# A change to a kernel

A Trainium2 kernel in Tile. Each change is traced through the code before it is run; then its result is given, and at the end why.

## The inputs

From the reference program:

~~~python
D_MODEL = 1024
BATCH = 1
SEQ = 512
DEPTH = 1
MIX_WIDTH = D_MODEL
NSA_WIDTH = MIX_WIDTH // 2
NSA_HEAD_DIM = 64
NSA_HEADS = NSA_WIDTH // NSA_HEAD_DIM
NSA_KV_HEADS = 2
NSA_GROUP = NSA_HEADS // NSA_KV_HEADS
NSA_KV_WIDTH = NSA_KV_HEADS * NSA_HEAD_DIM
CMP_STRIDE = 16
CMP_BLOCK = 2 * CMP_STRIDE
CMP_HIDDEN = 4 * NSA_HEAD_DIM
SEL_BLOCK = 64
N_SELECT = 16
WINDOW = 512
Q_BLOCK = 128
FORCED_SCORE = 1.0e4
MLSTM_WIDTH = MIX_WIDTH - NSA_WIDTH
MLSTM_HEADS = 4
MLSTM_V_DIM = MLSTM_WIDTH // MLSTM_HEADS
MLSTM_QK_DIM = MLSTM_V_DIM // 2
MLSTM_QK_WIDTH = MLSTM_HEADS * MLSTM_QK_DIM
MLSTM_CHUNK = 64
CONV_WIDTH = 4
REL_BUCKETS = 32
REL_MAX_DISTANCE = 128
MEM_TOKENS = 256
XATTN_HEADS = 4
XATTN_HEAD_DIM = D_MODEL // XATTN_HEADS
D_FF = -(-8 * D_MODEL // (3 * 256)) * 256
NORM_EPS = 1e-6
NEG_INF = -1.0e30
IN_WIDTH = sum(IN_SIZES)
IN_OFFSETS = tuple(int(o) for o in np.cumsum(IN_SIZES)[:-1])
DEPTH_2 = 2
N_A = DEPTH_2 // 2
N_B = DEPTH_2 - N_A
N_HEADS = 16
def setup_inputs(seed=0):
    out = dict(first_inputs(seed))
    for name, value in second_inputs(seed + 1).items():
        if name != "x":
            out[name + "_2"] = value
    return out
def setup_inputs(seed=0):
    import zlib
    import numpy as np
    out = dict(_drawn_inputs(seed))
    spreads = {}
    factors = {'cmp_pos_k': 8.0,
     'cmp_pos_v': 6.615,
     'conv_b': 5.522,
     'mlstm_norm': 3.57,
     'mix_norm_post': 3.404,
     'xattn_norm_pre': 4.263,
     'mem_norm': 2.747,
     'xattn_norm_post': 4.194,
     'ffn_norm_pre': 3.757,
     'ffn_norm_post': 5.925,
     'ffn1_norm_2': 8.0,
     'mix_norm_2': 8.0,
     'ffn2_norm_2': 8.0,
     'conv_b_pw1_2': 59.51,
     'conv_b_dw_2': 53.205,
     'conv_ln_g_2': 45.592,
     'conv_ln_b_2': 64.0,
     'conv_b_pw2_2': 61.584,
     'kv_norm_2': 26.468,
     'final_norm_2': 8.698}
    for name, (base, spread) in spreads.items():
        noise = np.random.default_rng([zlib.crc32(name.encode()), seed]).standard_normal(out[name].shape)
        drawn = base * np.exp(spread * noise) if base else spread * noise
        out[name] = __import__('jax').numpy.asarray(drawn.astype(out[name].dtype))
    for name, factor in factors.items():
        out[name] = (out[name] * factor).astype(out[name].dtype)
    return out
~~~

## The kernel

This version passes the check below. Parts that the changes do not touch are left out, as marked.

~~~python
import math
from contextlib import ExitStack
import numpy as np
import concourse.bass as bass
import concourse.tile as tile
from concourse import mybir
from concourse._compat import with_exitstack
F32 = mybir.dt.float32
F32R = mybir.dt.float32r
AF = mybir.ActivationFunctionType
ALU = mybir.AluOpType
P = 128
S = 512
D = 1024
KT = D // P
NT = S // P
DFF = 2816
FT = DFF // P
FH = FT // 2
MEM = 256
NEG = -1.0e30
FLOOR = 1.0e29
NSA_H = 8
BUCKETS = 32
CMP_N = 31
BW = 640
WB = (3, 4)
LAG = 3
XORDER = "Q0 Q1 Q2 P3 Q3 P4 S0 P5 S1 V0 Q4 Q5 P6 S2 V1 Q6 P7 Q7 S3 V2 V3"
WHOLE = slice(0, S)
HALVES = (slice(0, S // 2), slice(S // 2, S))
VECS = [
    ("mix_norm_pre", 8), ("mix_norm_post", 8), ("xattn_norm_pre", 8), ("mem_norm", 8),
    ("xattn_norm_post", 8), ("ffn_norm_pre", 8), ("ffn_norm_post", 8),
    ("ffn1_norm_0", 8), ("ffn1_norm_1", 8), ("mix_norm_0", 8), ("mix_norm_1", 8),
# ... lines 36 to 44 left out
VW = _o
@with_exitstack
def kernel_body(ctx: ExitStack, tc: tile.TileContext, t: dict, out: bass.AP, stop=None):
    nc = tc.nc
    const = ctx.enter_context(tc.tile_pool(name="const", bufs=1))
    act_p = ctx.enter_context(tc.tile_pool(name="act_p", bufs=1))
    wp = ctx.enter_context(tc.tile_pool(name="wp", bufs=3))
    dramp = ctx.enter_context(tc.tile_pool(name="dramp", bufs=1, space=bass.MemoryType.DRAM))
    uid = [0]
    def nm(s):
        uid[0] += 1
        return f"{s}_{uid[0]}"
    psum = ctx.enter_context(tc.tile_pool(name="psum", bufs=1, space=bass.MemoryType.PSUM))
    banks = {"mm": 2, "sc": 3, "tr": 2, "po": 1}
    turn = {"mm": ["mm", "tr", "mm", "tr", "po"], "at": ["sc"]}
    def ps_tile(tag):
        return psum.tile([P, 512], F32, tag=tag, bufs=banks[tag], name=nm(tag))
    def next_tile(kind):
        turn[kind].append(turn[kind].pop(0))
        return ps_tile(turn[kind][-1])
    def mm_tile():
        return next_tile("mm")
    def at_tile():
        return next_tile("at")
    def f32(ap):
        return ap.bitcast(F32)
    nhalf = const.tile([P, 4], F32, name="nhalf")
    nc.gpsimd.memset(nhalf, -0.5)
    nc.scalar.activation(const.tile([P, 4], F32, name="warm0"), nhalf, AF.Copy)
    vec = const.tile([P, VW], F32, name="vec")
    nc.scalar.dma_start(vec, t["vecs"])
    def load_x():
        xa = act_p.tile([P, KT, S], F32, name=nm("x"), tag="x")
        return xa, [xa[:, j] for j in range(KT)]
# ... lines 79 to 81 left out
    for j in range(KT):
        nc.sync.dma_start(x[j], t["xT"][j * P : (j + 1) * P, :])
        if j == KT - 2:
            w_next.append(wp.tile([P, D], F32, tag="wraw", bufs=WB[0], name="w_next"))
            nc.sync.dma_start(w_next[0], t["w_in_f"][1])
        if j == 0:
            w_first = wp.tile([P, D], F32, tag="wraw", bufs=WB[0], name="w_first")
# ... lines 89 to 91 left out
    ident = const.tile([P, P], F32, name="ident")
    nc.sync.dma_start(ident, t["ident"])
    tri = const.tile([P, P], F32, name="tri")
    nc.sync.dma_start(tri, t["tri"])
    t_strict = const.tile([P, P], F32, name="t_strict")
    nc.sync.dma_start(t_strict, t["tri_strict"])
    ones = const.tile([P, P], F32, name="ones")
    nc.vector.memset(ones, 1.0)
    def v(name, j):
        o = VOFF[name] + j
        return vec[:, o : o + 1]
# ... lines 103 to 116 left out
    def load_w(ap, width, raw=None, pieces=1, hp=1):
        if raw is None:
            raw = wp.tile([P, width], F32, tag="wraw", bufs=WB[0], name=nm("wraw"))
            nc.sync.dma_start(raw, ap)
        hi = wp.tile([P, width], F32R, tag="whi", bufs=WB[1], name=nm("whi"))
        lo = wp.tile([P, width], F32R, tag="wlo", bufs=WB[1], name=nm("wlo"))
        split(raw, hi, lo, pieces=pieces, hp=hp)
        return hi, lo
    def mm3(ps, lh, ll, rh, rl, start, stop):
        nc.tensor.matmul(ps, lh, rh, start=start, stop=False)
        nc.tensor.matmul(ps, lh, rl, start=False, stop=False)
        nc.tensor.matmul(ps, ll, rh, start=False, stop=stop)
    chain = []
    pe_order = ExitStack()
    def tick():
        if chain:
            chain[0][0] -= 1
            if chain[0][0] == 0:
                chain.pop(0)[1]()
    def order_pe():
        pe_order.enter_context(tc.manual_schedule(engines={mybir.EngineType.PE}))
    def free_pe():
        while chain:
            chain.pop(0)[1]()
        pe_order.close()
    def proj(ps, w, xs, ts=WHOLE):
        projs([(ps, w)], xs, ts)
    def projs(sets, xs, ts):
        for k in range(KT):
            sl = slice(k * P, (k + 1) * P)
            for ps, (hi, lo) in sets:
                mm3(ps[:, ts], hi[:, sl], lo[:, sl], xs[k][0][:, ts], xs[k][1][:, ts], k == 0, k == KT - 1)
                tick()
    def square_acc(src, j, state, ts=WHOLE, apart=False, eng=nc.gpsimd):
        if j == KT - 1 and apart:
            if "last" not in state:
                state["last"] = act_p.tile([P, S], F32, tag="sqlast", name=nm("sqlast"))
            nc.scalar.activation(state["last"][:, ts], src[:, ts], AF.Square)
            return
        sq = act_p.tile([P, S], F32, tag="sq", bufs=2, name=nm("sq"))
        nc.scalar.activation(sq[:, ts], src[:, ts], AF.Square)
        if j == 0:
            state["first"] = sq
        elif j == 1:
            state["acc"] = act_p.tile([P, S], F32, tag="sqacc", name=nm("sqacc"))
            eng.tensor_tensor(state["acc"][:, ts], state["first"][:, ts], sq[:, ts], ALU.add)
        else:
            eng.tensor_tensor(state["acc"][:, ts], state["acc"][:, ts], sq[:, ts], ALU.add)
    def inv_rms(state, eps=1e-6, ts=WHOLE, psum_only=False):
        if not state:
            for j in range(KT):
                square_acc(x[j], j, state, eng=nc.vector)
        sums = rms_sums(state, eps, ts)
        rt, pb = rms_rows(sums, ts)
        if psum_only:
            return rt, pb
        rb = act_p.tile([P, S], F32, tag="rb", bufs=2, name=nm("rb"))[:, : ts.stop - ts.start]
        nc.vector.tensor_copy(rb, pb)
        return rt, rb
    def rms_sums(state, eps, ts):
        n = (ts.stop - ts.start) // P
        pr = at_tile()
        accs = [state[k] for k in ("acc", "last") if k in state]
        for a, acc in enumerate(accs):
            for i in range(n):
                c = ts.start + i * P
                nc.tensor.matmul(pr[:, 4 * a + i : 4 * a + i + 1], acc[:, c : c + P], ones[:, 0:1], start=True, stop=True)
        ms = act_p.tile([P, 4], F32, tag="ms", bufs=2, name=nm("ms"))
        nc.vector.tensor_scalar(ms[:, :n], pr[:, :n], 1.0 / D, eps, ALU.mult, ALU.add)
        if len(accs) == 2:
            nc.vector.scalar_tensor_tensor(ms[:, :n], pr[:, 4 : 4 + n], 1.0 / D, ms[:, :n], ALU.mult, ALU.add)
        rt = act_p.tile([P, 4], F32, tag="rt", bufs=3, name=nm("rt"))
        nc.gpsimd.tensor_tensor(rt[:, :n], ms[:, :n], nhalf[:, :n], ALU.pow)
        return rt
    def rms_rows(rt, ts):
        n = (ts.stop - ts.start) // P
        pb = at_tile()
        for i in range(n):
            nc.tensor.transpose(pb[:, i * P : (i + 1) * P], rt[:, i : i + 1].to_broadcast([P, P]), ident)
        return rt, pb[:, : n * P]
    def split_x(j, gname):
        h = act_p.tile([P, S], F32R, tag=f"xh{j}", name=nm(f"xh{j}"))
        lo = act_p.tile([P, S], F32R, tag=f"xl{j}", name=nm(f"xl{j}"))
        split(x[j], h, lo, v(gname, j))
        return h, lo
    def post_norm_add(y, state, nxt):
        st2, xs = {}, []
        for j in range(KT):
            xs.append([act_p.tile([P, S], F32R, tag=f"x{q}{j}", name=nm(f"x{q}{j}")) for q in "hl"])
        def step(ts):
            sums = []
            def finish():
                _, rb = rms_rows(sums[0], ts)
                with tc.manual_schedule(engines={mybir.EngineType.DVE}):
                    for i in range(KT + LAG):
                        if i < KT:
                            nc.vector.tensor_tensor(y[i][:, ts], y[i][:, ts], rb, ALU.mult)
                            nc.gpsimd.tensor_tensor(x[i][:, ts], x[i][:, ts], y[i][:, ts], ALU.add)
                        if i >= LAG:
                            j = i - LAG
                            split(x[j][:, ts], xs[j][0][:, ts], xs[j][1][:, ts], v(nxt, j))
            chain.append([5, lambda: sums.append(rms_sums(state, 1e-6, ts))])
            chain.append([5, finish])
        return xs, st2, step
    def ffn(fp, xs, st, wg, wu, wd, out_cb, head=0, tail=0, step=None):
        r = []
        def up(p, pg, pu):
            if not r:
                r.append(inv_rms(st)[1])
            rb = r[0]
            gr = fp.tile([P, S], F32, tag="gr", bufs=2, name=nm("gr"))
            nc.vector.tensor_tensor(gr, pg, rb, ALU.mult)
            nc.scalar.activation(gr, gr, AF.Silu)
            su = fp.tile([P, S], F32, tag="su", bufs=2, name=nm("su"))
            nc.vector.tensor_tensor(su, pu, rb, ALU.mult)
            nc.vector.tensor_tensor(su, su, gr, ALU.mult)
            hh = fp.tile([P, S], F32R, tag=f"hh{p}", name=nm("hh"))
            hl = fp.tile([P, S], F32R, tag=f"hl{p}", name=nm("hl"))
            split(su, hh, hl)
            return hh, hl
        def down(half, n, ws, pd, h, ts=WHOLE):
            for k in range(FH):
                hi, lo = ws[k // 6]
                sl = slice(k % 6 * P, (k % 6 + 1) * P)
                mm3(pd[:, ts], hi[:, sl], lo[:, sl], h[k][0][:, ts], h[k][1][:, ts], k == 0, k == FH - 1)
                tick()
        for half in range(2):
            h = []
            nh = 0 if half else head
            ws = [[load_w(w[n], D, pieces=4) for w in (wg, wu)] for n in range(nh)]
            pss = [(mm_tile(), at_tile()) for n in range(nh)]
            for ts in HALVES:
                for n in range(nh):
                    projs(list(zip(pss[n], ws[n])), xs, ts)
            free_pe()
            for p in range(FH):
                n = half * FH + p
                if p < nh:
                    pg, pu = pss[p]
                else:
                    g = load_w(wg[n], D)
                    u = load_w(wu[n], D)
                    pg = mm_tile()
                    proj(pg, g, xs)
                    pu = at_tile()
                    proj(pu, u, xs)
                h.append(up(p, pg, pu))
            def load_down(n):
                return [load_w(wd[half, n][:, a * P : b * P], (b - a) * P) for a, b in ((0, 6), (6, FH))]
            nt = tail if half else 0
            for n in range(KT - nt):
                pd = mm_tile() if n % 2 else at_tile()
                down(half, n, load_down(n), pd, h)
                out_cb(half, n, pd, WHOLE)
            ws = {n: load_down(n) for n in range(KT - nt, KT)}
            pds = {n: mm_tile() if n % 2 else at_tile() for n in ws}
            if nt:
                order_pe()
            for ts in HALVES:
                for n in ws:
                    down(half, n, ws[n], pds[n], h, ts)
                    out_cb(half, n, pds[n], ts)
                if nt and step:
                    step(ts)
    def linear_out(xs, w, cb, tail=0, step=None):
        for n in range(KT - tail):
            wt = load_w(w[n], D)
            ps = mm_tile() if n % 2 else at_tile()
            proj(ps, wt, xs)
            cb(n, ps, WHOLE)
        ws = {n: load_w(w[n], D) for n in range(KT - tail, KT)}
        pss = {n: mm_tile() if n % 2 else at_tile() for n in ws}
        if tail:
            order_pe()
        for ts in HALVES:
            for n in ws:
                proj(pss[n], ws[n], xs, ts)
                cb(n, pss[n], ts)
            if step:
                step(ts)
    def dump():
        for j in range(KT):
            nc.sync.dma_start(out[j * P : (j + 1) * P, :], x[j])
    def open_pool(name, side, **kw):
        st_ = ExitStack()
        return st_, st_.enter_context(tc.tile_pool(name=name, bufs=1, side=side, **kw))
    raw0 = []
    xs, st = [], {}
    for j in range(KT):
        xs.append(split_x(j, "mix_norm_pre"))
        if j == 0:
            raw0.append(load_w(None, D, w_first, 2, 2))
    yn_s, yn = open_pool("yn", "left")
    ml_s, mp = open_pool("ml", "left")
    na_s, na = open_pool("na", "right")
    cmp_s, cq = open_pool("cq", "right")
    def feat(i):
        w = raw0.pop() if raw0 else load_w(t["w_in_f"][i], D, w_next.pop() if w_next else None, 2, 2)
        ps = mm_tile()
        proj(ps, w, xs)
        return ps
    cmpx = {}
    first = [feat(0), feat(1)]
    wide = load_w(t["w_in_f"][2], D)
    with tc.issue_after(last_hi[0].ins):
        for j in range(KT):
            square_acc(x[j], j, st, apart=True, eng=nc.vector)
    bq = cq
    relb = bq.tile([BUCKETS + 1, NSA_H], F32, name="relb")
    nc.vector.memset(relb[BUCKETS : BUCKETS + 1, :], NEG)
    nc.sync.dma_start(relb[0:BUCKETS, :], t["rel_bias_T"])
    onehot = bq.tile([P, 1024], F32, tag="Xh", name="onehot")[0 : BUCKETS + 1, 0:BW]
    nc.sync.dma_start(onehot, t["onehot"])
    flip = bq.tile([P, 2, 64], F32, tag="hidT", name="flip").rearrange("p a b -> p (a b)")
    nc.sync.dma_start(flip, t["flip"])
    urow = bq.tile([P, 1024], F32, tag="Xl", name="urow")[0:NSA_H, 0:BW]
    for c in range(2):
        pb = at_tile()
        sl = slice(c * 320, (c + 1) * 320)
        nc.tensor.matmul(pb[:NSA_H, :320], relb, onehot[:, sl], start=True, stop=True)
        nc.scalar.activation(urow[:, sl], pb[:NSA_H, :320], AF.Copy)
    uscr = dramp.tile([NSA_H, BW], F32, name="uscr")
    nc.scalar.dma_start(uscr, urow)
    got = []
    order_pe()
    chain.append([3, lambda: got.append(rms_sums(st, 1e-6, WHOLE))])
    chain.append([5, lambda: got.append(rms_rows(got[0], WHOLE)[1])])
    raw0.append(wide)
# ... lines 345 to 349 left out
    rb = act_p.tile([P, S], F32, tag="rb", bufs=2, name=nm("rb"))
    nc.vector.tensor_copy(rb, got[1])
    for ps, nme in zip(first, ("kc", "vc")):
        X = cq.tile([P, 2, 544], F32, name=f"X{nme}")
# ... lines 354 to 360 left out
    gsum = mp.tile([P, S], F32, name="gsum")
    nc.vector.tensor_tensor(gsum, ps, rb, ALU.mult)
    gsig = cq.tile([32, S], F32, name="gsig")
    nc.scalar.activation(gsig, gsum[0:32], AF.Sigmoid)
    _, T = load_x()
    def bias_tile(h):
        b = uscr[h : h + 1, 0:1]
        tf = mp.tile([P, 516], F32, tag=f"smo{h % 4}", name=nm("tf"))[:, :S]
        nc.scalar.dma_start(tf, bass.AP(tensor=b.tensor, offset=b.offset, ap=[[1, P], [1, S]]))
        pf = at_tile()
        nc.tensor.matmul(pf, flip, tf, start=True, stop=True)
        nc.scalar.activation(T[h], pf, AF.Copy, scale=-1.0)
    kz = {}
    for bi, br in enumerate(("slc", "win")):
        ps = feat(3 + bi) if bi else raw4
        for kv in range(2):
            z = na.tile([P, S], F32, name=f"kz_{br}{kv}")
# ... lines 378 to 382 left out
    kcz = na.tile([P, P], F32, name="kcz")
    nc.gpsimd.memset(kcz, 0.0)
    vbd = na.tile([P, P], F32, name="vbd")
    nc.gpsimd.memset(vbd, 0.0)
    w2 = cq.tile([P, 2, 2, P], F32, name="w2")
    nc.sync.dma_start(w2, t["cmp_w2"])
    def cmp_hidden(which, nme):
        X = cmpx[nme]
        Xp = cq.tile([P, 16, 2, 32], F32, tag="Xp", name=nm("Xp"))
# ... lines 392 to 397 left out
        Xh = cq.tile([P, 16, 64], F32R, tag="Xh", name=nm("Xh"))
        Xl = cq.tile([P, 16, 64], F32R, tag="Xl", name=nm("Xl"))
        split(Xp.rearrange("p a b c -> p a (b c)"), Xh, Xl)
        ph = at_tile()
        for c in range(4):
            hi, lo = load_w(t["cmp_w1"][which, c], 1024)
# ... lines 404 to 409 left out
    def cmp_out(which, ph):
        hid = cq.tile([64, 256], F32, tag="hid", name=nm("hid"))
        nc.scalar.activation(hid, ph[:64, :256], AF.Silu)
        pt = at_tile()
        for i in range(2):
            nc.tensor.transpose(pt[:, i * 64 : (i + 1) * 64], hid[:, i * P : (i + 1) * P], ident[0:64, 0:64])
        hidT = cq.tile([P, 2, 64], F32, tag="hidT", name=nm("hidT"))
        nc.vector.tensor_copy(hidT, pt[:, 0:128].rearrange("p (i c) -> p i c", i=2))
        pc = at_tile()
        if which == 0:
            for i in range(2):
# ... lines 421 to 431 left out
    for p in range(4):
        ps = feat(5 + p)
        q = na.tile([P, S], F32, name=f"qn{p}")
# ... lines 435 to 440 left out
    ig = act_p.tile([P, S], F32, tag="sq", bufs=2, name="ig")[0:4]
    fg = act_p.tile([P, S], F32, tag="sq", bufs=2, name="fg")[0:4]
# ... lines 443 to 445 left out
    ab = act_p.tile([P, S], F32, tag="sqacc", name="ab")[0:4]
# ... lines 447 to 450 left out
    Fc = act_p.tile([P, S], F32, tag="rb", bufs=2, name="Fc")[0:4]
    nc.vector.tensor_tensor_scan(Fc, ones[0:4, 0:1].to_broadcast([4, S]), fg, 0.0, ALU.mult, ALU.add)
    nc.vector.tensor_tensor(ig, ig, Fc, ALU.subtract)
    nM = act_p.tile([P, S], F32, tag="sqlast", name="nM")
# ... lines 455 to 457 left out
    nc.vector.tensor_tensor(fg, nM[0:4], Fc, ALU.subtract)
    pg = at_tile()
    for i in range(NT):
        nc.tensor.transpose(pg[:, i * 8 : i * 8 + 4], ig[:, i * P : (i + 1) * P], ident[0:4, 0:4])
        nc.tensor.transpose(pg[:, i * 8 + 4 : i * 8 + 8], fg[:, i * P : (i + 1) * P], ident[0:4, 0:4])
    Gt = mp.tile([P, NT, 4], F32, name="Gt")
    emt = mp.tile([P, NT, 4], F32, name="emt")
# ... lines 465 to 467 left out
    gtok = na.tile([P, NT, 24], F32, name="gtok")
    pg = at_tile()
    for i in range(NT):
        nc.tensor.transpose(pg[:, i * 32 : i * 32 + 24], gsig[0:24, i * P : (i + 1) * P], ident[0:24, 0:24])
    nc.vector.tensor_copy(gtok, pg[:, 0:128].rearrange("p (i c) -> p i c", i=4)[:, :, 0:24])
    def token_tiles(chunks, wd, xs_, ntok, cb, ws=None):
        per = 1024 // wd
        ws = ws or [load_w(c, 1024) for c in chunks]
        for i in range(ntok):
            ps = mm_tile()
            ts_ = slice(i * P, (i + 1) * P)
            for k in range(KT):
                hi, lo = ws[k // per]
                sl = slice((k % per) * wd, (k % per + 1) * wd)
                mm3(ps[:, :wd], xs_[k][0][:, ts_], xs_[k][1][:, ts_], hi[:, sl], lo[:, sl], k == 0, k == KT - 1)
                tick()
            cb(i, ps[:, :wd])
    vnsa = na.tile([P, NT, 256], F32, name="vnsa")
# ... lines 486 to 489 left out
    nw_s, nw = open_pool("nw", "right")
    ymix = []
    turn["mm"] = ["mm"]
    Pc = [nw.tile([P, P], F32, name=f"Pc{i}") for i in range(NT)]
    for i in range(NT):
        nc.gpsimd.memset(Pc[i], 0.0)
    def coef(sums, h, br, floor):
        sc = nw.tile([P, NT], F32, tag="coef", bufs=4, name=nm("coef"))
        if floor:
            nc.vector.tensor_scalar(sums, sums, 1e-30, None, ALU.max)
        nc.vector.reciprocal(sc, sums)
        nc.vector.tensor_tensor(sc, sc, gtok[:, :, 3 * h + br], ALU.mult)
        return sc
    def softmax_rows(ps, bias, ptile, sm, masked):
        nmx = nw.tile([P, 1], F32, tag="nmx", bufs=8, name=nm("nmx"))
        nc.vector.tensor_tensor_reduce(masked, ps, bias, 1.0, FLOOR, ALU.add, ALU.min, nmx)
        nc.scalar.activation(ptile, masked, AF.Exp, bias=nmx, scale=-1.0, accum_out=sm)
    def nsa_cmp(p):
        heads = (p, 4 + p)
        cs_ = [nw.tile([P, NT], F32, tag=f"cs{hx}", bufs=2, name=nm("cs")) for hx in range(2)]
        for i in range(NT):
# ... lines 511 to 513 left out
            for hx, h in enumerate(heads):
                c0 = 415 - 128 * i
                msk = nw.tile([P, 32], F32, tag="cmsk", bufs=4, name=nm("cmsk"))
# ... lines 517 to 523 left out
    def nsa_cmp_out(p):
        po = ps_tile("po")
        ptc = ps_tile("tr")
        for i in range(NT):
            nc.tensor.transpose(ptc[:, i * P : (i + 1) * P], Pc[i], ident)
        PcT = nw.tile([P, S], F32, tag="PcT", name=nm("PcT"))
        nc.vector.tensor_copy(PcT, ptc)
        nc.tensor.matmul(po, vbd, PcT, start=True, stop=False)
        return po
    def nsa_scores(p, bi, hx):
        br, h = ("slc", "win")[bi], p + 4 * hx
        sums = nw.tile([P, NT], F32, tag="sums", bufs=4, name=nm("sums"))
        Ps = []
        for i in range(NT):
            L = (i + 1) * P
            sc = ps_tile("sc")
            nc.tensor.matmul(sc[:, :L], qn[p][:, i * P : (i + 1) * P], kz[br, hx][:, :L], start=True, stop=True)
            pt_ = nw.tile([P, L], F32, tag=f"P{i}", bufs=3, name=nm("P"))
# ... lines 542 to 547 left out
    def nsa_transpose(hx, Ps):
        pt = nw.tile([P, 1280], F32, tag=f"PT{hx}", name=nm("PT"))
# ... lines 550 to 563 left out
    def nsa_values(po, bi, PT):
        o = 0
        for j in range(NT):
            n = S - j * P
            for hx in range(2):
                c0 = bi * 128 + hx * 64
                nc.tensor.matmul(po[64 * hx : 64 * hx + 64, j * P :], vnsa[:, j, c0 : c0 + 64],
                                 PT[hx][:, o : o + n], start=False, stop=bi == 1 and j == NT - 1)
            o += n
    units = [(p, bi, hx) for p in range(4) for bi in range(2) for hx in range(2)]
    live, PT, po = {}, {}, None
    nsa_cmp(0)
    for u in range(len(units) + 1):
        if u < len(units):
            live[u] = nsa_scores(*units[u])
        if u:
# ... lines 580 to 583 left out
            if hx == 1:
                nsa_values(po, bi, PT)
                if bi == 1:
                    yh = yn.tile([P, S], F32R, name=f"ynh{p}")
                    yl = yn.tile([P, S], F32R, name=f"ynl{p}")
                    split(po, yh, yl)
                    ymix.append((yh, yl))
            elif bi == 1 and p < 3:
                nsa_cmp(p + 1)
    qkm = []
    for c in range(4):
        ps = feat(9 + c)
        u = mp.tile([P, 516], F32, tag="smo3", name=nm("cu"))[:, : 3 + S]
        nc.gpsimd.memset(u[:, 0:3], 0.0)
        nc.vector.tensor_tensor(u[:, 3:], ps, rb, ALU.mult)
        a = mp.tile([P, 516], F32, tag=f"smo{c % 2}", name=nm("ca"))[:, :S]
# ... lines 600 to 603 left out
        if c < 2:
            zs = []
            for hf in range(2):
                z = mp.tile([P, S], F32, name=f"qm{c}{hf}")
# ... lines 608 to 612 left out
        else:
            z = mp.tile([P, S], F32, name=f"km{c}")
            nc.scalar.activation(z, a, AF.Silu, bias=v("conv_b", c))
            qkm.append(z)
    vml = mp.tile([P, NT, 4, 130], F32, name="vml")
    nc.gpsimd.memset(vml[:, :, :, 128:130], 1.0)
    for g in range(2):
        token_tiles([t["w_in_mv"][g, c] for c in range(2)], 256, xs, NT,
                    lambda i, ps, g=g: nc.scalar.activation(
                        vml[:, i, 2 * g : 2 * g + 2, 0:128], ps.rearrange("p (h d) -> p h d", h=2), AF.Copy,
                        scale=rt[:, i : i + 1]))
    smo = []
    for h in range(4):
        ps = feat(13 + h)
        z = mp.tile([P, 516], F32, tag=f"smo{h}", name=nm("smo"))[:, :S]
        nc.vector.tensor_tensor(z, ps, rb, ALU.mult)
        smo.append(z)
    nw_s.close()
    na_s.close()
    kv_s, kvm = open_pool("kvm", "right")
    kmem = [kvm.tile([P, MEM], F32, name=f"kmem{n}") for n in range(KT)]
    vmem = [kvm.tile([P, D], F32, name=f"vmem{i}") for i in range(2)]
    mm_s, mq = open_pool("mq", "right")
    mst, ms_ = {}, []
    for c in range(2):
        mraw = wp.tile([P, 4, MEM], F32, tag="wraw", bufs=WB[0], name=nm("memT"))
        nc.sync.dma_start(mraw, t["memT"][c].rearrange("p (k s) -> p k s", k=4))
        for k in range(4):
            j = 4 * c + k
            if j % 2 == 0:
                h2 = act_p.tile([P, 2, MEM], F32R, tag=f"xh{j // 2}", name=nm("memh"))
                l2 = act_p.tile([P, 2, MEM], F32R, tag=f"xl{j // 2}", name=nm("meml"))
            h, lo = h2[:, j % 2], l2[:, j % 2]
            split(mraw[:, k], h, lo, v("mem_norm", j))
            square_acc(mraw[:, k], j, mst, slice(0, MEM))
            ms_.append((h, lo))
    mrt, mrb = inv_rms(mst, ts=slice(0, MEM))
    lp_s, lp = open_pool("lp", "left")
    selh = lp.tile([P, 4, P], F32, name="selh")
    nc.gpsimd.memset(selh, 0.0)
    nc.scalar.dma_start(selh[0:4], t["selh"])
    for hp in range(2):
        As = {}
        for h in (2 * hp, 2 * hp + 1):
            pb = ps_tile("tr")
            nc.tensor.matmul(pb, selh[:, h], nM, start=True, stop=True)
            Mb = lp.tile([P, NT, P], F32, tag="Mb", name=nm("Mb"))
            pbv = pb.rearrange("p (i c) -> p i c", i=4)
            nc.vector.tensor_tensor(Mb, pbv, tri.unsqueeze(1).to_broadcast([P, NT, P]), ALU.add)
            for j in range(NT):
                n = S - j * P
                sc = ps_tile("sc")
                nc.tensor.matmul(sc[:, :n], qkm[2 + hp][:, j * P : (j + 1) * P], qkm[hp][h % 2][:, j * P :],
                                 start=True, stop=True)
                W = lp.tile([P, n], F32, tag=f"Wm{h % 2}{j}", name=nm("Wm"))
                nc.scalar.activation(W[:, 0:P], Mb[:, j], AF.Exp, bias=Gt[:, j, h : h + 1])
                if n > P:
                    nc.scalar.activation(W[:, P:], pb[:, (j + 1) * P :], AF.Exp, bias=Gt[:, j, h : h + 1])
                nc.vector.scalar_tensor_tensor(W, sc[:, :n], 0.125, W, ALU.mult, ALU.mult)
                As[h, j] = W
        yt = lp.tile([P, NT, 2, P], F32, tag="yt", name=nm("yt"))
        for i in range(NT):
            pn = ps_tile("sc").rearrange("p (h d) -> p h d", h=2)
            for hx in range(2):
                h = 2 * hp + hx
                for j in range(i + 1):
                    nc.tensor.matmul(pn[:, hx, 0:130], As[h, j][:, (i - j) * P : (i - j + 1) * P], vml[:, j, h],
                                     start=j == 0, stop=j == i)
            dn = lp.tile([P, 2], F32, tag="dn", bufs=4, name=nm("dn"))
            sq_ = lp.tile([P, 2], F32, tag="sqs", bufs=4, name=nm("sqs"))
            nsq = lp.tile([P, P], F32, tag="nsq", bufs=2, name=nm("nsq"))
            nc.scalar.activation(dn, pn[:, :, 128], AF.Abs)
            for hx in range(2):
                nc.scalar.activation(nsq, pn[:, hx, 0:P], AF.Square, accum_out=sq_[:, hx : hx + 1])
            nc.vector.tensor_tensor(dn, dn, emt[:, i, 2 * hp : 2 * hp + 2], ALU.max)
            nc.vector.scalar_tensor_tensor(dn, dn, 1e-6, dn, ALU.mult, ALU.mult)
            nc.vector.scalar_tensor_tensor(dn, sq_, 1.0 / 128, dn, ALU.mult, ALU.add)
            nc.gpsimd.tensor_tensor(dn, dn, nhalf[:, 0:2], ALU.pow)
            for hx in range(2):
                nc.vector.tensor_scalar(yt[:, i, hx], pn[:, hx, 0:P], dn[:, hx : hx + 1], None, ALU.mult)
        for hx in range(2):
            h = 2 * hp + hx
            nc.scalar.activation(smo[h], smo[h], AF.Sigmoid)
            tr = ps_tile("tr")
            for i in range(NT):
                nc.tensor.transpose(tr[:, i * P : (i + 1) * P], yt[:, i, hx], ident)
            nc.vector.tensor_tensor(smo[h], smo[h], tr, ALU.mult)
            yh = act_p.tile([P, S], F32R, tag=f"xh{4 + h}", name=nm("yh"))
            yl = act_p.tile([P, S], F32R, tag=f"xl{4 + h}", name=nm("yl"))
            split(smo[h], yh, yl, v("mlstm_norm", h))
            ymix.append((yh, yl))
    lp_s.close()
    ml_s.close()
    def mem_keys(n):
        w = load_w(t["w_xk"][n], D)
        ps = mm_tile()
        proj(ps, w, ms_, slice(0, MEM))
        nc.vector.tensor_tensor(kmem[n], ps[:, :MEM], mrb, ALU.mult)
    def mem_values(g, ws=None):
        token_tiles([t["w_xv"][g, c] for c in range(2)], 256, ms_, 2,
                    lambda i, ps: nc.scalar.activation(vmem[i][:, g * 256 : (g + 1) * 256], ps, AF.Copy,
                                                       scale=mrt[:, i : i + 1]), ws)
    for n in range(KT):
        mem_keys(n)
    for g in range(2):
        mem_values(g)
    xa, x = load_x()
    for j in range(KT):
        nc.sync.dma_start(x[j], t["xT"][j * P : (j + 1) * P, :])
    yp_s, yp = open_pool("yp", "left")
    y = [yp.tile([P, S], F32, name=f"y{j}") for j in range(KT)]
    yst = {}
    def y_cb(gname):
        def cb(n, ps, ts):
            square_acc(ps, n, yst, ts, True)
            nc.scalar.activation(y[n][:, ts], ps[:, ts], AF.Copy, scale=v(gname, n))
        return cb
    xs, st, norm = None, None, None
    def mix_step(ts):
        nonlocal xs, st, norm
        if norm is None:
            xs, st, norm = post_norm_add(y, yst, "xattn_norm_pre")
        norm(ts)
        mem_values(2 if ts == HALVES[0] else 3)
    linear_out(ymix, t["w_out"], y_cb("mix_norm_post"), 2, mix_step)
    yp_s.close()
    yn_s.close()
    mm_s.close()
    turn.update(mm=["mm", "tr"], at=["sc", "sc", "sc", "po"])
    if stop == "mix":
        dump()
        kv_s.close()
        return
    xp_s, xp = open_pool("xp", "left")
    qp_s, qp = open_pool("qp", "right")
    oh = []
    def x_proj(n):
        if n < head:
            ps = pss[n]
        else:
            wt = load_w(t["w_xq"][n], D)
            ps = mm_tile() if n % 2 else at_tile()
            proj(ps, wt, xs)
        return ps
    def x_query(n, ps):
        d = n % 2
        qf = qp.tile([P, S], F32, tag="qf", bufs=2, name=nm("qf"))
        nc.vector.scalar_tensor_tensor(qf, ps, 1.0 / 16.0, rb, ALU.mult, ALU.mult)
        h = qp.tile([P, S], F32R, tag=f"qxh{d}", bufs=2, name=nm("qxh"))
        lo = qp.tile([P, S], F32R, tag=f"qxl{d}", bufs=2, name=nm("qxl"))
        split(qf, h, lo)
        qx[n] = (h, lo)
    def x_scores(hd):
        km2, prs = [], []
        for d in range(2):
            h = qp.tile([P, MEM], F32R, tag=f"kh{d}", bufs=2, name=nm("kh"))
            lo = qp.tile([P, MEM], F32R, tag=f"kl{d}", bufs=2, name=nm("kl"))
            split(kmem[2 * hd + d], h, lo)
            km2.append((h, lo))
        for i in range(NT):
            sc = mm_tile()
            for d in range(2):
                q_, k_ = qx[2 * hd + d], km2[d]
                sl = slice(i * P, (i + 1) * P)
                mm3(sc[:, :MEM], q_[0][:, sl], q_[1][:, sl], k_[0], k_[1], d == 0, d == 1)
            st_ = qp.tile([P, 4], F32, tag="xst", bufs=8, name=nm("xst"))
            nc.vector.tensor_reduce(st_[:, 0:1], sc[:, :MEM], mybir.AxisListType.X, ALU.max, negate=True)
            pr = qp.tile([P, MEM], F32, tag="xpr", bufs=8, name=nm("xpr"))
            nc.scalar.activation(pr, sc[:, :MEM], AF.Exp, bias=st_[:, 0:1], accum_out=st_[:, 1:2])
            nc.vector.reciprocal(st_[:, 2:3], st_[:, 1:2])
            nc.gpsimd.tensor_scalar(pr, pr, st_[:, 2:3], 1.0, ALU.mult, ALU.mult)
            prs.append(pr)
        return prs
    def x_values(hd, prs):
        vs_ = []
        for m in range(2):
            h = qp.tile([P, 256], F32R, tag=f"vh{m}", name=nm("vh"))
            lo = qp.tile([P, 256], F32R, tag=f"vl{m}", name=nm("vl"))
            split(vmem[m][:, hd * 256 : hd * 256 + 256], h, lo)
            vs_.append((h, lo))
        pT = []
        for m in range(2):
            tr = at_tile()
            for i in range(NT):
                nc.tensor.transpose(tr[:, i * P : (i + 1) * P], prs[i][:, m * P : (m + 1) * P], ident)
            h = qp.tile([P, S], F32R, tag=f"pTh{m}", name=nm("pTh"))
            lo = qp.tile([P, S], F32R, tag=f"pTl{m}", name=nm("pTl"))
            split(tr, h, lo)
            pT.append((h, lo))
        for d in range(2):
            f = 2 * hd + d
            ps = mm_tile()
            for m in range(2):
                vh, vl = vs_[m]
                mm3(ps, vh[:, d * P : d * P + P], vl[:, d * P : d * P + P], pT[m][0], pT[m][1], m == 0, m == 1)
            h = xp.tile([P, S], F32R, name=f"oh{f}")
            lo = xp.tile([P, S], F32R, name=f"ol{f}")
            split(ps, h, lo)
            oh.append((h, lo))
    qx = {}
    head = 3
    ws = [load_w(t["w_xq"][n], D, pieces=4) for n in range(head)]
    pss = [mm_tile() if n % 2 else at_tile() for n in range(head)]
    for ts in HALVES:
        projs(list(zip(pss, ws)), xs, ts)
    free_pe()
    _, rb = inv_rms(st)
    prs = {}
    for step in XORDER.split():
        k, n = step[0], int(step[1:])
        if k == "P":
            pss[n:] = [x_proj(n)]
        elif k == "Q":
            x_query(n, pss[n])
        elif k == "S":
            prs[n] = x_scores(n)
        else:
            x_values(n, prs[n])
    qp_s.close()
    yp_s, yp = open_pool("yp2", "right")
    y = [yp.tile([P, S], F32, name=f"yx{j}") for j in range(KT)]
    yst = {}
    xs, st, step = post_norm_add(y, yst, "ffn_norm_pre")
    linear_out(oh, t["w_xo"], y_cb("xattn_norm_post"), 3, step)
    xp_s.close()
    yp_s.close()
    kv_s.close()
    if stop == "xattn":
        dump()
        return
    fs = ExitStack()
    fp = fs.enter_context(tc.tile_pool(name="fp", bufs=1))
    y = [fp.tile([P, S], F32, name=f"yf{j}") for j in range(KT)]
    yst = {}
    def ff_cb(half, n, ps, ts):
        if half == 0:
            nc.scalar.activation(y[n], ps, AF.Copy)
        else:
            nc.vector.tensor_tensor(y[n][:, ts], y[n][:, ts], ps[:, ts], ALU.add)
            square_acc(y[n], n, yst, ts, True)
            nc.scalar.activation(y[n][:, ts], y[n][:, ts], AF.Copy, scale=v("ffn_norm_post", n))
    xs2, st2, step = post_norm_add(y, yst, "ffn1_norm_0")
    ffn(fp, xs, st, t["wg0"], t["wu0"], t["wd0"], ff_cb, 2, 2, step)
    xs, st = xs2, st2
    fs.close()
    if stop == "ffn":
        dump()
        return
    last_add = [None]
    def half_ffn(xs, st, idx, nxt, head=0, tail=0, step=None, ap=False):
        st2, xs2 = {}, []
        def cb(half, n, ps, ts):
            last_add[0] = nc.vector.scalar_tensor_tensor(x[n][:, ts], ps[:, ts], 0.5, x[n][:, ts], ALU.mult, ALU.add)
            if half == 1:
                if nxt is not None:
                    xs2.append(split_x(n, nxt))
                square_acc(x[n], n, st2, ts, ap)
        with tc.tile_pool(name=f"fp{idx}", bufs=1) as fp:
            ffn(fp, xs, st, t[f"wg{idx}"], t[f"wu{idx}"], t[f"wd{idx}"], cb, head, tail,
                step and (lambda ts: step(st2, ts)))
        return xs2, st2
    xs, st = half_ffn(xs, st, 1, "mix_norm_0", head=2)
    if stop == "f1":
        dump()
        return
    rt, rb = inv_rms(st)
    cs = ExitStack()
    cp = cs.enter_context(tc.tile_pool(name="cp", bufs=1))
    conv = []
    macc = cp.tile([P, S], F32, name="macc")
    lst = {}
    dmask = cp.tile([P, 32], F32, name="dmask")
    nc.scalar.dma_start(dmask, t["dmask"])
    wtap = cp.tile([P, KT * 32], F32, name="wtap")
    nc.scalar.dma_start(wtap, t["w_tap"])
    G = 5
    def gate(j, pg, pa, gl, ts):
        gt = cp.tile([P, S], F32, tag="gt", bufs=2, name=nm("gt"))[:, ts]
        nc.vector.tensor_tensor(gt, pg[:, ts], rb[:, ts], ALU.mult)
        nc.scalar.activation(gt, gt, AF.Sigmoid, bias=v("b_pw1", KT + j))
        g = gl[:, 30 + ts.start : 30 + ts.stop]
        nc.vector.tensor_tensor(g, pa[:, ts], rb[:, ts], ALU.mult)
        nc.vector.scalar_tensor_tensor(g, g, v("b_pw1", j), gt, ALU.add, ALU.mult)
    def replicate(gl, R, ts):
        c0 = ts.start + 4 * G - 4 if ts.start else 0
        w = ts.stop + 4 * G - 4 - c0
        scr = dramp.tile([P, S + 4 * G], F32, tag="glscr", bufs=2, name=nm("glscr"))
        nc.sync.dma_start(scr[:, : w + 4], gl[:, c0 : c0 + w + 4])
        for r in range(4):
            a = scr[0:1, r : r + 1]
            nc.sync.dma_start(R[32 * r : 32 * r + 32, :, c0 : c0 + w],
                              bass.AP(tensor=a.tensor, offset=a.offset, ap=[[S + 4 * G, 32], [32 * (S + 4 * G), 4], [1, w]]))
    def glu_tiles(j):
        sets = [(at_tile(), load_w(t["w_pw1"][KT + j], D)), (mm_tile(), load_w(t["w_pw1"][j], D))]
        gl = cp.tile([P, 544], F32, tag="gl", bufs=3, name=nm("gl"))
        nc.gpsimd.memset(gl[:, 0:30], 0.0)
        R = cp.tile([P, 4, S + 4 * G - 4], F32, tag="R", bufs=2, name=nm("R"))
        wbd = cp.tile([P, 4 * G, 32], F32, tag="wbd", bufs=2, name=nm("wbd"))
        nc.gpsimd.tensor_tensor(wbd, dmask.unsqueeze(1).to_broadcast([P, 4 * G, 32]),
                                wtap[:, 32 * j : 32 * j + 4 * G].unsqueeze(2).to_broadcast([P, 4 * G, 32]), ALU.mult)
        conv.append(cp.tile([P, S], F32, name=f"conv{j}"))
        return sets, gl, R, wbd
    def glu(j, sets, gl, R, wbd, ts=WHOLE):
        if ts == WHOLE:
            for ps, w in sets:
                proj(ps, w, xs)
        else:
            projs(sets, xs, ts)
        gate(j, sets[0][0], sets[1][0], gl, ts)
        replicate(gl, R, ts)
    def depthwise(j, sets, gl, R, wbd, ts=WHOLE):
        pc = at_tile()
        for g in range(G):
            for cg in range(4):
# ... lines 927 to 930 left out
        c2 = cp.tile([P, S], F32, tag="c2", bufs=2, name=nm("c2"))[:, ts]
# ... lines 932 to 945 left out
    def ln_sums(ts):
        n = (ts.stop - ts.start) // P
        pr = at_tile()
        for last in range(2):
            for q, accs in enumerate(((macc, conv[-1]), (lst["acc"], lst["last"]))):
# ... lines 951 to 954 left out
        lm = cp.tile([P, 8], F32, tag="lm", bufs=2, name=nm("lm"))[:, : 2 * n]
        nc.vector.tensor_scalar(lm, pr[:, 0 : 2 * n], 1.0 / D, None, ALU.mult)
        nc.vector.scalar_tensor_tensor(lm, pr[:, 2 * n : 4 * n], 1.0 / D, lm, ALU.mult, ALU.add)
        m2 = cp.tile([P, 4], F32, tag="m2", bufs=2, name=nm("m2"))[:, :n]
# ... lines 959 to 961 left out
    def ln_mean(n, lm, m2, ts):
        pmu = at_tile()
        for i in range(n):
            nc.tensor.transpose(pmu[:, i * P : (i + 1) * P], lm[:, i : i + 1].to_broadcast([P, P]), ident)
        mu = cp.tile([P, S], F32, tag="mu", name=nm("mu"))[:, : n * P]
# ... lines 967 to 975 left out
    def ln_finish(n, lm, m2, ts):
        pb = at_tile()
        for i in range(n):
            nc.tensor.transpose(pb[:, i * P : (i + 1) * P], m2[:, i : i + 1].to_broadcast([P, P]), ident)
        for j in range(KT):
            c = conv[j][:, ts]
            last = nc.vector.tensor_tensor(c, c, pb[:, : n * P], ALU.mult)
            nc.scalar.activation(c, c, AF.Silu, bias=v("ln_b", j), scale=v("ln_g", j))
            split(c, ys[j][0][:, ts], ys[j][1][:, ts])
        return last
# ... lines 986 to 994 left out
    tl = glu_tiles(j)
    glu(j, *tl, ts=HALVES[0])
    depthwise(j - 1, *pend)
    ws = [load_w(t["w_pw2"][n], D, pieces=2) for n in range(2)]
    glu(j, *tl, ts=HALVES[1])
    nc.scalar.activation(cp.tile([P, 1], F32, name="warm"), ident[:, 0:1], AF.Silu)
    depthwise(j, *tl, ts=HALVES[0])
    ys = [[act_p.tile([P, S], F32R, tag=f"x{q}{j}", name=nm(f"c{q}{j}")) for q in "hl"] for j in range(KT)]
    sums = ln_sums(HALVES[0])
    ln_mean(*sums, HALVES[0])
    last = ln_finish(*sums, HALVES[0])
    depthwise(j, *tl, ts=HALVES[1])
    st2, xs2 = {}, []
    def pw2_cb(n, ps, ts):
        nc.vector.scalar_tensor_tensor(x[n], ps, v("b_pw2", n), x[n], ALU.add, ALU.add)
        xs2.append(split_x(n, "ffn2_norm_0"))
        square_acc(x[n], n, st2)
    with tc.issue_after(last.ins):
        ws += [load_w(t["w_pw2"][n], D, pieces=4) for n in (2, 3)]
    pss = [mm_tile() if n % 2 else at_tile() for n in range(4)]
    sums = []
    chain.append([8, lambda: sums.extend(ln_sums(HALVES[1]))])
    chain.append([5, lambda: ln_mean(*sums, HALVES[1])])
    chain.append([6, lambda: ln_finish(*sums, HALVES[1])])
    sets = list(zip(pss, ws))
    for ts in HALVES:
        projs(sets[:2], ys, ts)
        projs(sets[2:], ys, ts)
    free_pe()
    for n in range(KT):
        if n < 4:
            ps = pss[n]
        else:
            wt = load_w(t["w_pw2"][n], D)
            ps = mm_tile() if n % 2 else at_tile()
            proj(ps, wt, ys)
        pw2_cb(n, ps, WHOLE)
# ... lines 1032 to 1040 left out
    kp = kvs.enter_context(tc.tile_pool(name="kp", bufs=1))
    rt, rb = inv_rms(st)
    ksh = []
    for n in range(KT):
        w = load_w(t["w_k"][n], D)
        ps = mm_tile()
        proj(ps, w, xs)
        k_ = kp.tile([P, S], F32, tag=f"ksh{n}", name=f"ksh{n}")
        nc.vector.tensor_tensor(k_, ps, rb, ALU.mult)
        ksh.append(k_)
    vsh = kp.tile([P, NT, D], F32, name="vsh")
# ... lines 1052 to 1063 left out
    sp = ss.enter_context(tc.tile_pool(name="sp", bufs=1))
    at_out = []
    def stick_proj(ps, w, half):
        hi, lo = w
        for k in range(4 * half, 4 * half + 4):
            sl = slice(k * P, (k + 1) * P)
            mm3(ps, hi[:, sl], lo[:, sl], xs[k][0], xs[k][1], k == 0, k == KT - 1)
    def stick_scores(n, hx, ps):
        qz = sp.tile([P, S], F32, tag=f"qz{hx}", bufs=2, name=nm("qz"))
# ... lines 1073 to 1076 left out
        for i in range(NT):
            L = (i + 1) * P
            sc = mm_tile()
            nc.tensor.matmul(sc[:, :L], qz[:, i * P : (i + 1) * P], ksh[n][:, :L], start=True, stop=True)
            be = sp.tile([P, L], F32, tag=f"be{i}", bufs=2, name=nm("be"))
            ob = sp.tile([P, S + 1], F32, tag="ob", bufs=3, name=nm("ob"))
            rm = sp.tile([P, S], F32, tag="rm", bufs=3, name=nm("rm"))
            dg = sp.tile([P, P], F32, tag="dg", bufs=3, name=nm("dg"))
# ... lines 1085 to 1097 left out
    def stick_transpose(hx, Ws):
        pt = sp.tile([P, 1280], F32, tag=f"PT{hx}", bufs=1, name=nm("PT"))
        o = 0
        for js in ((0,), (1,), (2, 3)):
            tr = at_tile()
            c = 0
            for j in js:
# ... lines 1105 to 1113 left out
    def stick_values(n, PTs):
        po = at_tile()
        o = 0
        for j in range(NT):
# ... lines 1118 to 1123 left out
        h = kp.tile([P, S], F32R, tag=f"ksh{n}", name=f"sh{n}")
        lo = sp.tile([P, S], F32R, name=f"sl{n}")
        split(po, h, lo)
        at_out.append((h, lo))
    w = load_w(t["w_q"][0], D)
    qps = mm_tile()
    for half in range(2):
        stick_proj(qps, w, half)
    Wl, PTs = None, []
    for u in range(2 * KT + 1):
# ... lines 1134 to 1137 left out
        if n + 1 < KT:
            if hx == 0:
                w = load_w(t["w_q"][n + 1], D)
                qps = mm_tile()
            stick_proj(qps, w, hx)
        if u:
# ... lines 1144 to 1149 left out
    def wo_cb(n, ps, ts):
        nc.vector.tensor_tensor(x[n], x[n], ps, ALU.add)
        xs2.append(split_x(n, "ffn2_norm_1"))
        square_acc(x[n], n, st2)
    linear_out(at_out, t["w_o"], wo_cb)
    ss.close()
    kvs.close()
# ... lines 1157 to 1160 left out
    def final(st, ts):
        if ts == HALVES[0]:
            sums = []
            chain.append([5, lambda: sums.append(rms_sums(st, 1e-6, ts))])
            chain.append([5, lambda: rows.append(rms_rows(sums[0], ts)[1])])
            return
        rows.append(inv_rms(st, ts=ts, psum_only=True)[1])
        with tc.issue_after(last_add[0].ins):
            for ts, rb in zip(HALVES, rows):
                rs = act_p.tile([P, S], F32, tag="rb", bufs=2, name=nm("rs"))
# ... lines 1171 to 1182 left out
def _tile_cols(w):
    K, N = w.shape
    return np.ascontiguousarray(w.reshape(K // P, P, N // P, P).transpose(2, 1, 0, 3)).reshape(N // P, P, K)
def _tile_rows(w, per):
    K, N = w.shape
    return np.ascontiguousarray(w.reshape(K // (P * per), per, P, N).transpose(0, 2, 1, 3)).reshape(-1, P, per * N)
def _quarters(w):
    return np.stack([_tile_rows(w[:, g : g + 256], 4) for g in range(0, w.shape[1], 256)])
def _tile_down(w):
    a = w.reshape(2, FH, P, KT, P).transpose(0, 3, 2, 1, 4)
    return np.ascontiguousarray(a).reshape(2, KT, P, FH * P)
def _bucket(d):
    n = np.maximum(d, 0)
    nf = np.maximum(n, 1).astype(np.float32)
    big = 16 + (np.log(nf / np.float32(16)) / np.float32(math.log(8.0)) * np.float32(16)).astype(np.int32)
    return np.where(n < 16, n, np.minimum(big, BUCKETS - 1))
def _layout(i):
# ... lines 1200 to 1231 left out
    d["w_in_mv"] = _quarters(mv)
    wo = i["w_out"][0]
    d["w_out"] = _tile_cols(np.concatenate([wo[:512][pair], wo[512:]], axis=0))
    d["cmp_w1"] = np.stack([_tile_rows(i["cmp_w1_k"][0], 4), _tile_rows(i["cmp_w1_v"][0], 4)])
    w2 = np.stack([np.concatenate([i[n][0], i[n][0]], axis=1) for n in ("cmp_w2_k", "cmp_w2_v")])
# ... lines 1237 to 1255 left out
    def col(a):
        return a.reshape(-1, P).T
    gbias = np.zeros((P, 2), f)
    gbias[32:36, 0], gbias[64:68, 1] = i["mlstm_gate_bias"][0][0], i["mlstm_gate_bias"][0][1]
    vs = {
        "mix_norm_pre": col(i["mix_norm_pre"][0]), "mix_norm_post": col(i["mix_norm_post"][0]),
        "xattn_norm_pre": col(i["xattn_norm_pre"][0]), "mem_norm": col(i["mem_norm"][0]),
        "xattn_norm_post": col(i["xattn_norm_post"][0]), "ffn_norm_pre": col(i["ffn_norm_pre"][0]),
# ... lines 1264 to 1278 left out
def kernel(**inputs):
    import concourse.bacc as _bacc
    from concourse.bass_utils import run_bass_kernel_spmd as _run
    arrays = _layout({k: np.asarray(a) for k, a in inputs.items()})
    nc = _bacc.Bacc("TRN2", target_bir_lowering=False, num_devices=1)
    t = {k: nc.dram_tensor(k, a.shape, mybir.dt.from_np(a.dtype), kind="ExternalInput").ap() for k, a in arrays.items()}
    out = nc.dram_tensor("outT", (D, S), F32, kind="ExternalOutput").ap()
    with tile.TileContext(nc, schedule_with_timeline_sim=True) as tc:
        kernel_body(tc, t, out)
    r = _run(nc, [arrays], core_ids=[0])
    return np.ascontiguousarray(np.asarray(r.results[0]["outT"]).T)[None]
~~~

## The check

Each version is built for the chip and then run in the instruction-level simulator with its race detector on. The run must end, and the outputs must be finite and agree with the reference within bounds. A version can fail by a data race, a semaphore race, a deadlock, NaN or inf, wrong values, a read of memory that it has not written, or a refusal by the build. The simulator fills memory that was never written with NaN and refuses most reads of bytes that still belong to an earlier tile. Tile gives a tile its slot at its first write; tiles of one tag take their slots in the order in which the code first writes them, while other ready work may be reordered; a deadlock over slots is found when the kernel is built.

## Change 1, to the kernel above

~~~diff
--- before.py
+++ after.py
@@ -244,7 +244,7 @@
             h = []
             nh = 0 if half else head
             ws = [[load_w(w[n], D, pieces=4) for w in (wg, wu)] for n in range(nh)]
-            pss = [(mm_tile(), at_tile()) for n in range(nh)]
+            pss = [(mm_tile(), mm_tile()) for n in range(nh)]
             for ts in HALVES:
                 for n in range(nh):
                     projs(list(zip(pss[n], ws[n])), xs, ts)
@@ -714,7 +714,7 @@
                                                        scale=mrt[:, i : i + 1]), ws)
     for n in range(KT):
         mem_keys(n)
-    for g in range(2):
+    for g in range(4):
         mem_values(g)
     xa, x = load_x()
     for j in range(KT):
@@ -733,8 +733,7 @@
         if norm is None:
             xs, st, norm = post_norm_add(y, yst, "xattn_norm_pre")
         norm(ts)
-        mem_values(2 if ts == HALVES[0] else 3)
-    linear_out(ymix, t["w_out"], y_cb("mix_norm_post"), 2, mix_step)
+    linear_out(ymix, t["w_out"], y_cb("mix_norm_post"), 3, mix_step)
     yp_s.close()
     yn_s.close()
     mm_s.close()
@@ -812,7 +811,7 @@
     qx = {}
     head = 3
     ws = [load_w(t["w_xq"][n], D, pieces=4) for n in range(head)]
-    pss = [mm_tile() if n % 2 else at_tile() for n in range(head)]
+    pss = [mm_tile() for n in range(head)]
     for ts in HALVES:
         projs(list(zip(pss, ws)), xs, ts)
     free_pe()
~~~

### Trace

1. Hunks in order.
   - `ffn` head: `pss` pairs become two `mm_tile()` instead of one mm and one at (PSUM tags mm/tr versus sc/po).
   - `mem_values` loop goes from 2 to 4 groups, before `load_x`.
   - `mix_step` loses `mem_values(2/3)`; the mix `linear_out` tail goes from 2 to 3.
   - The x-query head takes three `mm_tile()` instead of at, mm, at.

2. PSUM demand of the ffn head. The last printed setting is `turn.update(mm=["mm", "tr"], at=["sc", "sc", "sc", "po"])`. Four consecutive mm tiles are two mm and two tr, against `banks` of 2 and 2. That is an exact fit, with every bank held until `up(0)`. Does anything inside the two `projs` passes need mm or tr? The ticks call `rms_sums` and `rms_rows`, both through `at_tile()`. `up(0)` calls `inv_rms`, also at. The next `mm_tile()` is at p=2, after `up(0)` and `up(1)` were traced and could release. Closed.

3. Earlier holders of those four banks: xattn tail n=5 and 7, ffn tail n=7. Their readers are `y_cb` on ScalarE, or the vector add in `ff_cb`. Neither waits on a later matmul, so PE in its fixed order only pauses.

4. `mem_values` for g=0..3. `w_xv[g, c]` with g up to 3 covers `vmem[:, g*256:(g+1)*256]`, ending at 1024 = D. Each `mm_tile` is read by one ScalarE Copy. `ms_` (tags xh0..3, xl0..3) and `mrt` are alive. The chain is empty, so `tick()` does nothing. V0..V3 still find all columns written.

5. Removed calls: what went with them? 16 ticks per call. Half 0 of the mix norm was traced during `mem_values(2)`; now `chain` counts down in the second half of `linear_out`, 3×8 = 24 ticks: `rms_sums` after 5, `finish` after 10. Half 1 fires in the x-query `projs(HALVES[0])`, again 24 ticks. The second-half projections read xs half 1 only after that point, so every element is written before its read.

6. Does `finish` for half 0 block itself? It first-writes new xs tiles xh4..7 while old `ymix[4..7]` in those slots are still read by n=5..7 half 1. DVE order there: at i=7 comes `y[7]*rb`, then `split(x[4])`. All eight multiplications precede the blocked split, so `pb` is released. The remaining linear_out matmuls need only weights split earlier, ymix and banks already held; `y_cb` is ScalarE plus GpSimd. No edge leads back, and PE reaches the end of n=7, releasing xh4..7. xh0..3 are free sooner than before.

7. Mix tail banks with `turn["mm"]=["mm"]`, at = sc: n=5 mm, n=6 sc, n=7 mm; then pr and pb on sc. That is mm 2 of 2 and sc 3 of 3. Weight slots: three of `WB[1]`=4. `square_acc` recreates "acc" only at j=1, which remains a WHOLE call since 8-3=5.

8. x-query head: mm, tr, mm. The two mm slots come from mix n=5 and 7, released by ScalarE. Chain pr, pb take sc, sc; `inv_rms` takes sc, po. P3 takes tr, whose second slot is free.

9. Removing at calls shifts the four-step rotation, with po at each fourth call. A tile held on po while a needed one lands on po would hang if its release needs PE work ordered behind the needed one. Counting from the update: P4 = 5 (sc), V0 = 6,7, P6 = 8 (po), V1 = 9,10; po returns at V2's 12, after Q6 reads P6. linear_out takes 15–18, its half-0 pair 19 and 20 (po; call 16 is long read). ffn n=6 is 52 (po) and the half-1 pb is 56 (po); call 52 is released by the vector add, which needs no later PE work. Closed.

10. Critical place: pw2 holds pss[0] and pss[2] while `ln_finish` must supply ys half 1. half_ffn ends at 86, `inv_rms` 88. Assuming one at per glu and per depthwise, plus three for the first LN, gives 108. pss are 109, 110 (sc); pr 111 (sc), pmu 112 (po), pb 113 (sc), reusing pr's slot once `lm` is written. No hang. The loop lines 986–994 and parts of `depthwise` and the LN functions are left out, so the count rests on the printed calls.

11. mm parity: each head adds two mm calls, an even shift, so later mm/tr alternation is unchanged. Whether left-out lines reset `turn` before the later half_ffn calls is not shown.

12. No new SBUF tile, operand or DMA appears. Riskiest is the exact four-bank fit in the ffn head, closed by `up(0)` preceding p=2; the pw2 rotation comes next. No fault is found, so a pass is forecast.

Verdict before the run: it passes the check (chance of passing: 83 in 100).

### Result

The version passed the check.

## Why change 1 passed

A near version deadlocked:

~~~text
DeadlockException: Deadlock detected!
Tile kh_945_4615 (needed by I-4617, InstActivation from kernel.py::109) is waiting for a slot of tag 'kh0' of pool 'qp' (bufs=2); all of that tag's slots are held by kh_887_4373, kh_907_4464.
Tile kh_947_4619 (needed by I-4621, InstActivation from kernel.py::109) is waiting for a slot of tag 'kh1' of pool 'qp' (bufs=2); all of that tag's slots are held by kh_889_4377, kh_909_4468.
Tile vh_961_4675 (needed by I-4677, InstActivation from kernel.py::109) is waiting for a slot of tag 'vh0' of pool 'qp' (bufs=1); all of that tag's slots are held by vh_923_4524.
[cut]
~~~

From that version to this one:

~~~diff
--- before.py
+++ after.py
@@ -245,5 +245,5 @@
             nh = 0 if half else head
             ws = [[load_w(w[n], D, pieces=4) for w in (wg, wu)] for n in range(nh)]
-            pss = [(mm_tile(), at_tile()) for n in range(nh)]
+            pss = [(mm_tile(), mm_tile()) for n in range(nh)]
             for ts in HALVES:
                 for n in range(nh):
@@ -734,5 +734,5 @@
             xs, st, norm = post_norm_add(y, yst, "xattn_norm_pre")
         norm(ts)
-    linear_out(ymix, t["w_out"], y_cb("mix_norm_post"), 5, mix_step)
+    linear_out(ymix, t["w_out"], y_cb("mix_norm_post"), 3, mix_step)
     yp_s.close()
     yn_s.close()
@@ -812,5 +812,5 @@
     head = 3
     ws = [load_w(t["w_xq"][n], D, pieces=4) for n in range(head)]
-    pss = [mm_tile() if n % 2 else at_tile() for n in range(head)]
+    pss = [mm_tile() for n in range(head)]
     for ts in HALVES:
         projs(list(zip(pss, ws)), xs, ts)
~~~

The place nearest to breaking is the tail of `linear_out` for `t["w_out"]`. Under `order_pe()`, PE runs half 0 of every tail column before half 1 of any. All tail weights and PSUM tiles therefore stay held until half 1.

With tail 3, n = 5, 6, 7 need three `whi`/`wlo` pairs of `WB = (3, 4)`'s four. n = 5 and 7 take both "mm" banks (`turn["mm"] = ["mm"]`, `"mm": 2`), and n = 6 takes one "sc", leaving two for `rms_sums` and `rms_rows`.

With tail 5, n = 3..7 need five pairs of four and three "mm" tiles (3, 5, 7) of two. Half 0 of n = 7 waits for slots that n = 3 frees only after its half 1, which PE's order puts later. Either shortage closes a cycle.

The printed message does not name those tiles. It shows `kh0`, `kh1` and `vh0` of pool `qp`, which belong to `x_scores` and `x_values`; likely they are downstream, held because their matmuls sit behind the stalled PE order. The other two differing hunks have in the near version the form the passing kernel had. The rule, slots per tag against tiles held in a fixed order, comes from the code and the checker's slot accounting.

On a chip. No chip run of this version is shown, and a pass in the simulator leaves that open.

The trace in hindsight. Step 7 decided it: "mm 2 of 2 and sc 3 of 3" and "three of `WB[1]`=4" recount correctly. The counts of 16 and 24 ticks, at calls 52, 56, 86, 88 and 108, and the even mm shift of step 11 also recount. Step 12 called the ffn head riskiest; the near version broke in the tail of step 7, which fits "mm" just as exactly. Step 10 rested on left-out lines for `depthwise`, `ln_sums` and the glu loop, and step 11 left a possible reset of `turn` open. The pass settles that neither deadlocks in the build, not what those lines contain.

To carry over. When a tail of columns is run in halves under a fixed PE order, count the weight pairs and the PSUM tiles of each tag that it holds at once against their `bufs`; one more than fits is a cycle.
